# A change to a kernel

A Trainium2 kernel in Tile for eight cores. Each change is traced through the code before it is run; then its result is given, and at the end why.

## The inputs

From the reference program:

~~~python
D_MODEL = 1024
BATCH = 1
SEQ = 256
DEPTH = 1
ATT_HEADS = 8
HEAD_DIM = 64
ATT_WIDTH = ATT_HEADS * HEAD_DIM
MOBA_BLOCK = 256
MOBA_TOPK = 3
Q_CHUNK = 64
ATT_SCALE = 1.0 / math.sqrt(HEAD_DIM)
SSM_WIDTH = D_MODEL // 2
SSM_GROUP = 16
SSM_GROUPS = SSM_WIDTH // SSM_GROUP
SSM_STATE = 64
DT_MIN = 1e-3
DT_MAX = 1e-1
D_FF = 2816
N_ADA = 9
EPS = 1e-6
NEG = -1e30
IN_SPLITS = [ATT_WIDTH, 2 * ATT_WIDTH, 3 * ATT_WIDTH, 3 * ATT_WIDTH + SSM_WIDTH,
             3 * ATT_WIDTH + SSM_WIDTH + D_MODEL]
IN_COLS = 3 * ATT_WIDTH + SSM_WIDTH + 2 * D_MODEL
kernel_name = "hybrid_moba_s5_macaron_adaln"
_first_inputs = setup_float32
_narrow_inputs = setup_float32
~~~

The reference program's inputs, by name, type and shape, before any split over the cores:

~~~text
x: bfloat16 [1, 256, 1024]
c: bfloat16 [1, 1024]
w_ada: bfloat16 [1, 1024, 9216]
b_ada: bfloat16 [1, 9216]
norm_ffn1: bfloat16 [1, 1024]
w_ffn1_in: bfloat16 [1, 1024, 5632]
w_ffn1_out: bfloat16 [1, 2816, 1024]
norm_mix: bfloat16 [1, 1024]
w_in: bfloat16 [1, 1024, 4096]
lam_re: bfloat16 [1, 32, 64]
lam_im: bfloat16 [1, 32, 64]
log_dt: bfloat16 [1, 32]
ssm_b_re: bfloat16 [1, 32, 64, 16]
ssm_b_im: bfloat16 [1, 32, 64, 16]
ssm_c_re: bfloat16 [1, 32, 16, 64]
ssm_c_im: bfloat16 [1, 32, 16, 64]
ssm_d: bfloat16 [1, 512]
w_glu: bfloat16 [1, 512, 512]
b_glu: bfloat16 [1, 512]
w_br_att: bfloat16 [1, 512, 1024]
w_br_ssm: bfloat16 [1, 512, 1024]
w_out: bfloat16 [1, 1024, 1024]
norm_ffn2: bfloat16 [1, 1024]
w_ffn2_in: bfloat16 [1, 1024, 5632]
w_ffn2_out: bfloat16 [1, 2816, 1024]
norm_final: bfloat16 [1024]
~~~

## The kernel

This version passes the check below. Parts that the changes do not touch are left out, as marked.

~~~python
import contextlib
import math
import numpy as np
import concourse.bass as bass
from concourse import mybir
F32 = mybir.dt.float32
BF = mybir.dt.bfloat16
A = mybir.AluOpType
ACTF = mybir.ActivationFunctionType
X = mybir.AxisListType.X
ENG = mybir.EngineType
D = 1024
NH = 352
KD = 8
L = 4
EPS = 1e-6
NKV = 8 + 65
ALL8 = ("core_a", "core_b", "hbm")
SHARED = {"fg", "fth", "fth1", "fa1", "fu", "cm", "send", "gth", "q"}
KORD = (0, 4, 1, 5, 2, 6, 3, 7)
HID = ((0, 128), (128, 128), (256, 96))
def input_shard_spec():
# ... lines 23 to 37 left out
def _bf16(a):
    import ml_dtypes
    return np.asarray(a).astype(ml_dtypes.bfloat16)
def _own_table():
    t = np.zeros((8, 128, 9), dtype=np.float32)
    for r in range(8):
        t[r, :, r] = 1.0
        t[r, :, 8] = 2.0 ** (-(r + 1))
    return t
def _rel_table():
    p = np.arange(128)[:, None]
    k0 = np.arange(128)[None, :]
    k1 = np.arange(256)[None, :]
    ra = np.where(k0 <= p, k0 - p, -1e33)
    rb = np.where(k1 <= p + 128, k1 - (p + 128), -1e33)
    return _bf16(np.concatenate([ra, rb], axis=1).astype(np.float32))
def kernel(tc, ins, outs):
    nc = tc.nc
    PE, V, S, P, SP = nc.tensor, nc.vector, nc.scalar, nc.gpsimd, nc.sync
    out = outs[0]
    RG = [list(range(8))]
# ... lines 59 to 63 left out
    with contextlib.ExitStack() as es:
        W = es.enter_context(tc.sbuf_pool(name="w", bufs=1))
        T = es.enter_context(tc.sbuf_pool(name="tmp", bufs=3))
        psA = es.enter_context(tc.psum_pool(name="psA", bufs=3))
        psB = es.enter_context(tc.psum_pool(name="psB", bufs=2))
        psC = es.enter_context(tc.psum_pool(name="psC", bufs=2))
        psD = es.enter_context(tc.psum_pool(name="psD", bufs=1))
        cnt = [0]
        def sb(shape, dt=F32, name=None):
            cnt[0] += 1
            if name in SHARED:
                return T.tile(shape, dt, name=f"{name}_{cnt[0]}", tag=name)
            return W.tile(shape, dt, name=f"{name or 't'}_{cnt[0]}", tag=f"{name or 't'}_{cnt[0]}")
        def ps(pool, shape, dt=F32):
            cnt[0] += 1
            tag = {id(psA): "A", id(psB): "B", id(psC): "C", id(psD): "D"}[id(pool)]
            return pool.tile(shape, dt, name=f"ps{tag}_{cnt[0]}", tag=tag)
        def mm(o, l, r, start, stop):
            return PE.matmul(o, l, r, start=start, stop=stop, skip_group_check=True)
        es.enter_context(tc.manual_schedule(engines={ENG.PE, ENG.DVE, ENG.Activation, ENG.Pool, ENG.SP}))
        r0 = sb([128, 8, 2], F32, "r0")
        r1 = sb([128, 8, 3], F32, "r1")
        r2 = sb([128, 8, 4], F32, "r2")
        rE1 = [sb([128, 8, 128], BF, "rE1") for _ in range(2)]
        rE2 = [sb([128, 8, 128], BF, "rE2") for _ in range(2)]
        rE2s = [sb([128, 8, 1], F32, "rE2s") for _ in range(2)]
        rA = [sb([128, 4, 128], BF, "rA") for _ in range(2)]
# ... lines 91 to 96 left out
        rE7s = [sb([128, 8, 1], F32, "rE7s") for _ in range(2)]
        bufs = [r0, r1, r2] + rE1 + rE2 + rE2s + rA + rS + rE4 + rE5 + rE5s + rE6 + rE7 + rE7s
        c_sb = sb([128, 8], BF, "c")
        SP.dma_start(out=c_sb[:], in_=ins["c"][0].rearrange("(p k) -> p k", p=128))
        x_sb = sb([128, 2, D], BF, "x")
        for h in range(2):
            S.dma_start(out=x_sb[:, h, :], in_=ins["x"][0, h * 128:h * 128 + 128, :])
        spid = SP.partition_id()
        def wcols(w, c0, n):
            return w[0].rearrange("(k p) c -> p k c", p=128)[:, :, bass.ds(c0, n)]
        ada_src = ins["w_ada"][0].rearrange("(p k) c -> p k c", p=128)
        wad = [sb([128, 8, n], BF, "wada") for n in (256, 384, 512)]
        def load_ada(i, c0, n):
            for k in range(0, 8, 4):
                SP.dma_start(out=wad[i][:, k:k + 4, :], in_=ada_src[:, k:k + 4, bass.ds(spid * n + c0, n)])
        load_ada(0, 0, 256)
        own = sb([128, 9], F32, "own")
        def load_ffn_in(w, step):
            t = sb([128, KD, 2, NH], BF, "wfi")
            src = w[0].rearrange("(k p) (u c) -> p k u c", p=128, u=2)
            for k, n in step:
                if n == 1:
                    SP.dma_start(out=t[:, k, :, :], in_=src[:, k, :, bass.ds(spid * NH, NH)])
                else:
                    for u in range(2):
                        SP.dma_start(out=t[:, k:k + n, u, :], in_=src[:, k:k + n, u, bass.ds(spid * NH, NH)])
            return t
        def load_ffn_out(w):
            t = sb([128, 3, D], BF, "wfo")
            SP.dma_start(out=t[:, 0:2, :], in_=w[0, 0:256, :].rearrange("(k p) d -> p k d", p=128))
            SP.dma_start(out=t[0:96, 2, :], in_=w[0, 256:352, :])
            return t
        wfi1 = load_ffn_in(ins["w_ffn1_in"], [(kk, 1) for kk in KORD])
        SP.dma_start(out=own[:], in_=odram[bass.ds(spid, 1), :, :].rearrange("o p c -> p (o c)"))
        wfo1 = load_ffn_out(ins["w_ffn1_out"])
        load_ada(1, 2048, 384)
        xo_sb = sb([128, 2, 128], BF, "xo")
        SP.dma_start(out=xo_sb[:], in_=ins["x"][0].rearrange("(h p) d -> p h d", p=128)[:, :, bass.ds(spid * 128, 128)])
        win = sb([128, KD, 576], BF, "win")
        for dst, c0, n in ((64, 1536 + spid * 64, 64), (128, spid * 64, 64), (192, 512 + spid * 64, 64),
                           (256, 1024 + spid * 64, 64), (320, 2048 + spid * 128, 128), (448, 3072 + spid * 128, 128)):
            SP.dma_start(out=win[:, :, dst:dst + n], in_=wcols(ins["w_in"], c0, n))
        rel = sb([128, 384], BF, "rel")
        SP.dma_start(out=rel[:], in_=rdram[:, :])
        load_ada(2, 5120, 512)
        wglu = sb([128, 4, 512], BF, "wglu")
        for b in range(4):
            SP.dma_start(out=wglu[:, b, :], in_=ins["w_glu"][0].rearrange("(R b c) f -> b R c f", R=8, b=4)[b])
        wbra = sb([128, 4, 128], BF, "wbra")
        wbrs = sb([128, 4, 128], BF, "wbrs")
        for t, w in ((wbra, "w_br_att"), (wbrs, "w_br_ssm")):
            for b in range(4):
                SP.dma_start(out=t[:, b, :], in_=ins[w][0].rearrange("(R b c) f -> b R c f", R=8, b=4)[b])
        bglu = sb([1, 512], BF, "bglu")
        SP.dma_start(out=bglu[:], in_=ins["b_glu"][0:1, :])
        wout = sb([128, KD, 128], BF, "wout")
        SP.dma_start(out=wout[:], in_=ins["w_out"][0].rearrange("(k p) c -> p k c", p=128))
        nfb = sb([128, 128], BF, "nfb")
        SP.dma_start(out=nfb[:], in_=ins["norm_final"].rearrange("(o d) -> o d", o=1)[:, bass.ds(spid * 128, 128)].partition_broadcast(128))
        wfi2 = load_ffn_in(ins["w_ffn2_in"], ((0, 2), (2, 2), (4, 2), (6, 2)))
        wfo2 = load_ffn_out(ins["w_ffn2_out"])
        idb = sb([128, 128], BF, "idb")
        S.dma_start(out=idb[:], in_=idram[:, :])
        prm = sb([128, 6], BF, "prm")
        kv = sb([128, NKV], F32, "kv")
        tpar = sb([104, 128], BF, "tpar")
        P.dma_start(out=tpar[0:72, :], in_=ins["b_ada"][0].rearrange("(r d) -> r d", d=128))
        P.dma_start(out=tpar[72:80, :], in_=ins["norm_ffn1"][0].rearrange("(r d) -> r d", d=128))
        for g2 in range(2):
            P.dma_start(
                out=prm[64 * g2:64 * g2 + 64, 4:6],
                in_=ins["log_dt"][0:1].rearrange("o (j g) -> o g j", g=2)[:, g2, :].partition_broadcast(64),
            )
        P.dma_start(out=prm[:, 0:2], in_=ins["lam_re"][0].rearrange("(j g) p -> (g p) j", j=2))
        P.dma_start(out=prm[:, 2:4], in_=ins["lam_im"][0].rearrange("(j g) p -> (g p) j", j=2))
        P.dma_start(out=kv[:], in_=kdram[0:1, :].partition_broadcast(128))
        P.dma_start(out=tpar[96:104, :], in_=ins["norm_final"].rearrange("(r d) -> r d", d=128))
        P.dma_start(out=tpar[80:88, :], in_=ins["norm_mix"][0].rearrange("(r d) -> r d", d=128))
        P.dma_start(out=tpar[88:96, :], in_=ins["norm_ffn2"][0].rearrange("(r d) -> r d", d=128))
        b_sb = sb([128, 2, 2, 16], BF, "bsb")
        cc_sb = sb([16, 2, 2, 2, 64], BF, "ccsb")
        dcol = sb([128, 1], BF, "dcol")
        ones_b = sb([128, 512], BF, "ones_b")
        V.memset(ones_b[:], 1.0)
        dpt = ps(psD, [128, 512])
        def warm(n):
            for _ in range(n):
                mm(dpt[:], ones_b[:, 0:128], ones_b[:], True, True)
        warm(14)
        onef = sb([128, 128], F32, "onef")
        V.memset(onef[:], 1.0)
# ... lines 188 to 193 left out
        Cblk = sb([128, 2, 2, 64], BF, "Cblk")
# ... lines 195 to 197 left out
        semi = [0]
        def xch(dst, src, repeat=None, rearrange=None, sizes=None):
            sem = cc.sems[semi[0]]
            semi[0] += 1
            kw = dict(repeat=repeat) if repeat else dict(rearrange=rearrange)
            inc = cc.remote_dma_broadcast_einops(dst[:], src, remote_sem=sem, sizes=sizes, **kw)
            cc.wait_inc(sem, inc, acquire=[dst[:]])
        AG = "R p f -> S p R f"
        cth = sb([128, 8], F32, "cth")
# ... lines 207 to 220 left out
        P.tensor_tensor(rs1[:], ms1[:], half[:, 0:2], A.pow)
        def ada_part(i, nj, rbuf):
            p = ps(psC, [128, nj])
            for j in range(nj):
                for k in range(8):
                    mm(p[:, j:j + 1], wad[i][:, k, j * 128:j * 128 + 128], csl[:, k:k + 1], k == 0, k == 7)
            e = sb([128, nj], F32, "e")
            V.tensor_copy(e[:], p[:])
            xch(rbuf, e[:], repeat=AG)
# ... lines 230 to 234 left out
        P.dma_start(out=b_sb[:, 0], in_=ins["ssm_b_re"][0].rearrange("(j g) p c -> (g p) j c", j=2))
        P.dma_start(out=b_sb[:, 1], in_=ins["ssm_b_im"][0].rearrange("(j g) p c -> (g p) j c", j=2))
        P.dma_start(out=cc_sb[:, 0], in_=ins["ssm_c_re"][0].rearrange("(j g) c p -> c j g p", j=2))
        P.dma_start(out=cc_sb[:, 1], in_=ins["ssm_c_im"][0].rearrange("(j g) c p -> c j g p", j=2))
# ... lines 239 to 243 left out
        pT = sb([128, 104], F32, "pT")
# ... lines 245 to 259 left out
        MAGIC = 12582912.0
# ... lines 261 to 275 left out
        for k in KORD:
# ... lines 277 to 279 left out
            else:
                S.activation(hT[k][:], src, ACTF.Identity, scale=gs0[:, k:k + 1], bias=m0[:, k:k + 1])
        def rs_sum(recv):
            p = ps(psC, [128, 128])
            for R in range(8):
                mm(p[:], idb[:], recv[:, R, :], R == 0, R == 7)
            return p
        def send_norm(xn, gcol, rx, rsx):
            pay = sb([128, 128], BF, "pay")
            V.tensor_scalar(pay[:], xn, gcol, None, A.mult)
            xch(rx, pay[:], repeat=AG)
            sq = sb([128, 128], BF, "sq")
            S.activation(sq[:], xn, ACTF.Square)
            sp = ps(psC, [128, 1])
            mm(sp[:], sq[:], ones_b[:, 0:1], True, True)
            spay = sb([128, 1], F32, "spay")
            V.tensor_scalar(spay[:], sp[:], 1.0 / D, EPS / 8, A.mult, A.add)
            xch(rsx, spay[:], repeat=AG)
        def norm_a(rsx, std):
            ms = sb([128, 1], F32, "msr")
            V.tensor_reduce(ms[:], rsx[:, :, 0], X, A.add)
            rs = sb([128, 1], F32, "rsr")
            P.tensor_tensor(rs[:], ms[:], half[:, 0:1], A.pow)
            stdb = None
            if std:
                stdb = sb([128, 1], BF, "stdb")
                V.tensor_tensor(stdb[:], ms[:], rs[:], A.mult)
            dg = sb([128, 128], F32, "dg")
            V.tensor_scalar(dg[:], idf[:], rs[:], None, A.mult)
            return dg, stdb
        def norm_b(dgs, rbc, srow):
            dg, stdb = dgs
            bp = ps(psC, [128, 256])
            if stdb is not None:
                mm(bp[0:1, 128:256], stdb[:], idb[:], True, True)
            mm(bp[:, 0:128], onef[:], dg[:], True, True)
            if stdb is not None:
                S.copy(srow, bp[0:1, 128:256])
            S.copy(rbc, bp[:, 0:128])
        TR = sb([128, 2, 2, 2, 65], F32, "TR")
        TU = sb([128, 2, 2, 2, 65], F32, "TU")
# ... lines 321 to 323 left out
        P.tensor_scalar(TR[:, 1, 0], s65, -1.0, 0.0, A.mult, A.add)
        P.tensor_copy(TR[:, 1, 1], c65)
        P.tensor_copy(TU[:, 0, 0], c65)
        P.tensor_scalar(TU[:, 0, 1], s65, -1.0, 0.0, A.mult, A.add)
        P.tensor_copy(TU[:, 1, 0], s65)
        P.tensor_copy(TU[:, 1, 1], c65)
        ctp = ps(psC, [128, 2, 2, 16], BF)
        for ri in range(2):
            for j in range(2):
                PE.transpose(ctp[:, ri, j, :], cc_sb[:, ri, j].rearrange("c g p -> c (g p)"), idb[0:16, 0:16])
        cT = sb([128, 2, 2, 16], F32, "cT")
        V.tensor_copy(cT[:], ctp[:])
        for j in range(2):
            for g2 in range(2):
                hp = slice(64 * g2, 64 * g2 + 64)
                c0 = 16 * (2 * j + g2)
                P.tensor_copy(Cblk[hp, 0, j, c0:c0 + 16], cT[hp, 0, j])
                P.tensor_scalar(Cblk[hp, 1, j, c0:c0 + 16], cT[hp, 1, j], -1.0, 0.0, A.mult, A.add)
        gu1 = [ps(psA, [128, 2, 256]) for _ in HID]
        for k in KORD:
            for i, (o, n) in enumerate(HID):
                for u in range(2):
                    mm(gu1[i][:n, u, :], wfi1[:, k, u, o:o + n], hT[k][:], k == 0 and u == 0, k == KD - 1)
        ar = sb([128, 2, 8], F32, "ar")
        ai = sb([128, 2, 8], F32, "ai")
# ... lines 349 to 367 left out
        tm = [sb([128, 2, 16], F32, "tm") for _ in range(2)]
        fre = q3[:].unsqueeze(2).broadcast_to([128, 2, 16])
        fim = q5[:].unsqueeze(2).broadcast_to([128, 2, 16])
        V.tensor_tensor(tm[0][:], b_sb[:, 0], fre, A.mult)
# ... lines 372 to 376 left out
        def cmul(out_re, out_im, ure, uim, are, aim, neg_im):
            shp = [128, 2, 4, 16]
            ub = [u.unsqueeze(2).broadcast_to(shp) for u in (ure, uim)]
            ab = [a.unsqueeze(3).broadcast_to(shp) for a in (are, aim)]
            t = [sb(shp, F32, f"cmul{i}") for i in range(4)]
            V.tensor_tensor(t[0][:], ub[0], ab[0], A.mult)
            V.tensor_tensor(t[1][:], ub[1], ab[1], A.mult)
            V.tensor_tensor(t[2][:], ub[0], ab[1], A.mult)
            V.tensor_tensor(t[3][:], ub[1], ab[0], A.mult)
            V.tensor_tensor(out_re, t[0][:], t[1][:], A.subtract)
            if neg_im:
                V.scalar_tensor_tensor(out_im, t[2][:].rearrange("p a b c -> p (a b c)"), -1.0, t[3][:].rearrange("p a b c -> p (a b c)"), A.mult, A.subtract)
            else:
                V.tensor_tensor(out_im, t[2][:], t[3][:], A.add)
        Gc = sb([128, 2, 2, 4, 16], BF, "Gc")
        cmul(Gc[:, 0], Gc[:, 1], bb[:, 0], bb[:, 1], ar[:, :, 0:4], ai[:, :, 0:4], False)
        for j in range(2):
            for g2 in range(2):
                hp = slice(64 * g2, 64 * g2 + 64)
                c0 = 16 * (2 * j + g2)
                P.tensor_copy(Gblk[hp, :, j, 0:4, c0:c0 + 16], Gc[hp, :, j])
        d0 = sb([128, 2, 2, 33], F32, "d0")
        for ri in range(2):
            V.tensor_copy(d0[:, ri], mag[:, :, 7:8].broadcast_to([128, 2, 33]))
        V.memset(d0[:, :, :, 0:1], 0.0)
        x0T = sb([128, 256], F32, "x0T")
        x1 = [sb([128, 128], F32, "x1") for _ in range(2)]
        ada1 = sb([128, 24], F32, "ada1")
        acts = [sb([128, 3, 128], BF, "act") for _ in range(2)]
        def evac(send, yps):
            S.copy(send[:, 0:4, :], yps[0][:])
            V.tensor_copy(send[:, 4:8, :], yps[1][:])
        for h in range(2):
            hs = slice(h * 128, h * 128 + 128)
            for i, (o, n) in enumerate(HID):
                th = sb([128, 128], BF, "fth1")
                S.activation(th[:n], gu1[i][:n, 0, hs], ACTF.Silu)
                V.tensor_tensor(acts[h][:n, i, :], th[:n], gu1[i][:n, 1, hs], A.mult)
        warm(1)
        ada_part(1, 3, r1)
        for h in range(2):
            send = sb([128, 8, 128], BF, "send")
            yps = []
            for mh in range(2):
                yp = ps(psB, [128, 4, 128])
                yps.append(yp)
                for m4 in range(4):
                    m = mh * 4 + m4
                    for i, (o, n) in enumerate(HID):
                        mm(yp[:, m4, :], wfo1[:n, i, m * 128:m * 128 + 128], acts[h][:n, i, :], i == 0, i == 2)
            evac(send, yps)
            xch(rE1[h], send[:], rearrange="R p S f -> S p R f")
        dum = sb([1, 1], F32, "dum")
        S.activation(dum[:], hpi[0:1, :], ACTF.Exp)
        tp = ps(psC, [128, 256], BF)
        for h in range(2):
            PE.transpose(tp[:, h * 128:h * 128 + 128], xo_sb[:, h, :], idb[:])
        S.copy(x0T[:], tp[:])
        nown = sb([128, 3], F32, "nown")
        ntm = sb([128, 3, 8], F32, "ntm")
        ohb = own[:, 0:8].unsqueeze(1)
        V.tensor_tensor(ntm[:], pT[:, 80:104].rearrange("p (n k) -> p n k", k=8), ohb.broadcast_to([128, 3, 8]), A.mult)
        V.tensor_reduce(nown[:], ntm[:], X, A.add)
        V.tensor_tensor(ada1[:], r1[:].rearrange("p r j -> p (r j)"), pT[:, 16:40], A.add)
        a1t = sb([128, 3, 8], F32, "a1t")
        a1o = sb([128, 3], F32, "a1o")
        V.tensor_tensor(a1t[:], ada1[:].rearrange("p (v k) -> p v k", k=8), ohb.broadcast_to([128, 3, 8]), A.mult)
        sh2b = sb([128, 8], BF, "sh2b")
        V.tensor_copy(sh2b[:], ada1[:, 8:16])
        V.tensor_reduce(a1o[:], a1t[:], X, A.add)
        gt1 = sb([128, 1], F32, "gt1")
        V.tensor_scalar(gt1[:], a1o[:, 0:1], 0.5, None, A.mult)
        gsc2 = sb([128, 1], F32, "gsc2")
        V.scalar_tensor_tensor(gsc2[:], a1o[:, 2:3], 1.0, nown[:, 0:1], A.add, A.mult)
        zin = [sb([128, 4, 33], F32, "zin") for _ in range(2)]
        z = [sb([128, 4, 33], F32, "z") for _ in range(2)]
        V.memset(zin[0][:, :, 0:1], 0.0)
        rbc2 = sb([128, 256], F32, "rbc2")
        srow2 = [sb([1, 128], BF, "srow") for _ in range(2)]
        qT = [sb([64, 128], BF, "qT") for _ in range(2)]
        kT = sb([64, 256], BF, "kT")
        vt = sb([128, 2, 64], BF, "vt")
        u2 = [sb([128, 2, 32], BF, "u2") for _ in range(2)]
        gth = [sb([128, 2, 128], BF, "gthm") for _ in range(2)]
        tsg = [sb([128, 128], F32, "tsg") for _ in range(2)]
        gr = [sb([128, 2, 128], BF, "gr") for _ in range(2)]
        shr = sb([1, 256], BF, "shr")
        shc = sb([128, 3], F32, "shc")
        st = [dict(), dict()]
        def rb(h):
            return rbc2[:, h * 128:h * 128 + 128]
        def mix_x1(h):
            p = rs_sum(rE1[h])
            V.scalar_tensor_tensor(x1[h][:], p[:], gt1[:], x0T[:, h * 128:h * 128 + 128], A.mult, A.add)
            send_norm(x1[h][:], gsc2[:], rE2[h], rE2s[h])
        def shift2():
            p = ps(psB, [1, 192])
            for k in range(KD):
                mm(p[:], sh2b[:, k:k + 1], win[:, k, 64:256], k == 0, k == KD - 1)
            S.copy(shr[:, 64:256], p[:])
            S.copy(shr[:, 0:64], p[:, 0:64])
            pc = ps(psB, [128, 3])
            for j, (c0, n) in enumerate(((256, 64), (320, 128), (448, 128))):
                for k in range(KD):
                    mm(pc[:n, j:j + 1], win[:, k, c0:c0 + n], sh2b[:, k:k + 1], k == 0, k == KD - 1)
            V.tensor_copy(shc[0:64, 0:1], pc[0:64, 0:1])
            V.tensor_scalar(shc[:, 1:3], pc[:, 1:3], 0.5, None, A.mult)
        def mA(h):
            X2 = rE2[h]
            up = ps(psA, [128, 128])
            for k in range(KD):
                mm(up[:], win[:, k, 0:128], X2[:, k, :], k == 0, False)
            dgs = norm_a(rE2s[h], True)
            qk = ps(psA, [128, 128])
            st[h]["qk"] = qk
            for k in range(KD):
                mm(qk[:], win[:, k, 128:256], X2[:, k, :], k == 0, False)
            vp = ps(psC, [128, 64])
            for k in range(KD):
                mm(vp[:], X2[:, k, :], win[:, k, 256:320], k == 0, k == KD - 1)
            norm_b(dgs, rb(h), srow2[h][:])
            mm(up[:], shr[:, 0:128], srow2[h][:], False, True)
            mm(qk[:], shr[:, 128:256], srow2[h][:], False, True)
            for ip in range(2):
                hp = slice(64 * ip, 64 * ip + 64)
                V.tensor_tensor(
                    u2[h][hp],
                    up[hp].rearrange("p (m q i) -> p i q m", q=2, i=2)[:, ip],
                    rb(h)[hp].rearrange("p (m q i) -> p i q m", q=2, i=2)[:, ip],
                    A.mult,
                )
            S.copy(vt[:, h, :], vp[:])
        def mB(h):
            wp = ps(psB, [128, 4, 32])
            for ri in range(2):
                for j in range(2):
                    for q in range(2):
                        mm(wp[:, ri * 2 + j, :], WinT[:, q, ri, j, :], u2[h][:, q, :], q == 0, q == 1)
            Pm = sb([128, 2, 4, 32], F32, "Pm")
            lo = 32 * h
            V.tensor_tensor(
                Pm[:], wp[:].unsqueeze(1).broadcast_to([128, 2, 4, 32]),
                TR[:, :, :, :, 1 + lo:33 + lo].rearrange("p a r j m -> p a (r j) m"), A.mult)
            V.tensor_tensor(zin[h][:, :, 1:33].rearrange("p (a j) m -> p a j m", a=2), Pm[:, :, 0:2, :], Pm[:, :, 2:4, :], A.add)
            V.tensor_tensor_scan(
                z[h][:].rearrange("p a m -> p (a m)"), d0[:].rearrange("p r j m -> p (r j m)"),
                zin[h][:].rearrange("p a m -> p (a m)"), 0.0, A.mult, A.add)
            if h == 0:
                V.tensor_copy(zin[1][:, :, 0:1], z[0][:, :, 32:33])
            Qm = sb([128, 2, 4, 32], F32, "Qm")
            V.tensor_tensor(
                Qm[:], z[h][:, :, 0:32].unsqueeze(1).broadcast_to([128, 2, 4, 32]),
                TU[:, :, :, :, lo:32 + lo].rearrange("p a r j m -> p a (r j) m"), A.mult)
            Xs = sb([128, 2, 2, 32], BF, "Xs")
            V.tensor_tensor(Xs[:], Qm[:, :, 0:2, :], Qm[:, :, 2:4, :], A.add)
            st[h]["Xs"] = Xs
        def mC(h):
            qk = st[h]["qk"]
            gp = ps(psA, [128, 2, 128])
            for g in range(2):
                for k in range(KD):
                    mm(gp[:, g], win[:, k, 320 + 128 * g:448 + 128 * g], rE2[h][:, k, :], k == 0, k == KD - 1)
            V.scalar_tensor_tensor(qT[h][:], qk[0:64], 0.125, rb(h)[0:64], A.mult, A.mult)
            V.tensor_tensor(kT[:, h * 128:h * 128 + 128], qk[64:128], rb(h)[64:128], A.mult)
            V.tensor_tensor(gr[h][:], gp[:], rb(h).unsqueeze(1).broadcast_to([128, 2, 128]), A.mult)
        def mD(h):
            nk = 128 * (h + 1)
            Xs = st[h]["Xs"]
            sp = ps(psB, [128, 256])
            mm(sp[:, :nk], qT[h][:], kT[:, :nk], True, True)
            yp = ps(psC, [128, 2, 32])
            for qi in range(2):
                for qs in range(qi + 1):
                    mm(yp[:, qi, :], Dm[:, qi - qs, :], u2[h][:, qs, :], qs == 0, False)
                for ri in range(2):
                    for j in range(2):
                        mm(yp[:, qi, :], CAblk[:, ri, j, 2 * qi:2 * qi + 2, :].rearrange("p s c -> p (s c)"), Xs[:, ri, j, :],
                           False, ri == 1 and j == 1)
            ypf = yp[:].rearrange("p q m -> p (q m)")
            g1 = sb([128, 64], F32, "g1")
            S.activation(g1[:], ypf, ACTF.Square)
            sc = sb([128, 256], F32, "sc")
            rl = rel[:, 0:128] if h == 0 else rel[:, 128:384]
            V.scalar_tensor_tensor(sc[:, :nk], rl, own[:, 8:9], sp[:, :nk], A.mult, A.add)
            g2 = sb([128, 64], F32, "g2")
            V.tensor_scalar(g2[:], g1[:], 0.044715, 1.0, A.mult, A.add)
            nmx = sb([128, 1], F32, "nmx")
            V.tensor_reduce(nmx[:], sc[:, :nk], X, A.max, negate=True)
            g3 = sb([128, 64], F32, "g3")
            V.tensor_tensor(g3[:], g2[:], ypf, A.mult)
            g4 = sb([128, 64], F32, "g4")
            S.activation(g4[:], g3[:], ACTF.Tanh, scale=math.sqrt(2 / math.pi))
            pr = sb([128, 256], BF, "pr")
            sm = sb([128, 1], F32, "sm")
            S.activation(pr[:, :nk], sc[:, :nk], ACTF.Exp, bias=nmx[:], accum_out=sm[:])
            yg = sb([128, 64], BF, "yg")
            V.scalar_tensor_tensor(yg[:], g4[:], 1.0, ypf, A.add, A.mult)
            xch(rS[h], yg[:], repeat="R (b c) f -> S (R c) b f", sizes={"c": 16})
            V.reciprocal(sm[:], sm[:])
            pn = sb([128, 256], BF, "pn")
            V.scalar_tensor_tensor(pn[:, :nk], pr[:, :nk], sm[:], rbc2[:, :nk], A.mult, A.mult)
            st[h]["pn"] = pn
        def mE(h):
            nk = 128 * (h + 1)
            pn = st[h]["pn"]
            pt = ps(psB, [128, 256], BF)
            for kb in range(h + 1):
                PE.transpose(pt[:, kb * 128:kb * 128 + 128], pn[:, kb * 128:kb * 128 + 128], idb[:])
            pts = sb([128, 256], BF, "pts")
            V.tensor_copy(pts[:, :nk], pt[:, :nk])
            yt = ps(psC, [64, 128])
            for kb in range(h + 1):
                mm(yt[:], vt[:, kb, :], pts[:, kb * 128:kb * 128 + 128], kb == 0, kb == h)
            ya = sb([64, 128], BF, "ya")
            S.activation(ya[:], yt[:], ACTF.Identity, bias=shc[0:64, 0:1])
            xch(rA[h], ya[:], repeat="R (b c) f -> S (R c) b f", sizes={"c": 16})
            for g in range(2):
                S.activation(gth[h][:, g], gr[h][:, g], ACTF.Tanh, scale=0.5, bias=shc[:, 1 + g:2 + g])
            P.tensor_scalar(tsg[h][:], gth[h][:, 1], 1.0, 1.0, A.mult, A.add)
        bgl2 = sb([1, 4, 8, 16], BF, "bgl2")
        wglu2 = sb([128, 4, 4, 128], BF, "wglu2")
        def glu_perm(ts):
            for t in ts:
                P.tensor_copy(
                    wglu2[:, :, t, :].rearrange("p b (R c) -> p b R c", R=8),
                    wglu[:].rearrange("p b (R t c) -> p t b R c", R=8, t=4)[:, t])
        def mix_merge(h):
            rSv = rS[h][:].rearrange("p (i b) f -> p b i f", i=2)
            zt = sb([128, 4, 128], BF, "zt")
            ys = sb([128, 4, 2, 64], BF, "ys")
            for m2 in range(2):
                zp = ps(psB, [128, 2, 128])
                for mi in range(2):
                    mt = 2 * m2 + mi
                    mm(zp[:, mi, :], bgl2[:, mt].rearrange("o R c -> o (R c)"), ones_b[0:1, 0:128], True, False)
                    for b in range(4):
                        mm(zp[:, mi, :], wglu2[:, b, mt, :], rSv[:, b], False, b == 3)
                S.activation(zt[:, 2 * m2:2 * m2 + 2], zp[:], ACTF.Tanh, scale=0.25)
            ap_ = ps(psA, [128, 128])
            for b in range(4):
                mm(ap_[:], wbra[:, b, :], rA[h][:, b, :], b == 0, b == 3)
            for b in range(4):
                V.scalar_tensor_tensor(
                    ys[:, b], zt[:, b, :].rearrange("p (i f) -> p i f", i=2), 1.0, rSv[:, b], A.add, A.mult)
            sp_ = ps(psA, [128, 2, 2, 32])
            for b in range(4):
                mm(sp_[:].rearrange("p i q m -> p (i q m)"), wbrs[:, b, :], ys[:, b].rearrange("p i f -> p (i f)"), b == 0, b == 3)
            ma = sb([128, 128], F32, "ma")
            V.scalar_tensor_tensor(ma[:], gth[h][:, 0], 1.0, ap_[:], A.add, A.mult)
            msx = sb([128, 32, 2, 2], F32, "msx")
            V.tensor_tensor(
                msx[:].rearrange("p m q i -> p i q m"),
                sp_[:], tsg[h][:].rearrange("p (m q i) -> p i q m", q=2, i=2), A.mult)
            mg = sb([128, 128], BF, "mg")
            V.scalar_tensor_tensor(mg[:], ma[:], 4.0, msx[:].rearrange("p m q i -> p (m q i)"), A.mult, A.add)
            xch(rE4[h], mg[:], repeat=AG)
        x2 = [sb([128, 128], F32, "x2") for _ in range(2)]
        x2t = [sb([128, 128], F32, "x2t") for _ in range(2)]
        def mix_out(h):
            p = ps(psC, [128, 128])
            for k in range(KD):
                mm(p[:], wout[:, k, :], rE4[h][:, k, :], k == 0, k == KD - 1)
            V.scalar_tensor_tensor(x2[h][:], p[:], gt2[:], x1[h][:], A.mult, A.add)
            send_norm(x2[h][:], gsc3[:], rE5[h], rE5s[h])
        rbc3 = [sb([128, 128], F32, "rbc3") for _ in range(2)]
        shc3 = sb([128, 6], F32, "shc3")
        def shift3():
            pc = ps(psC, [128, 6])
            for i, (o, n) in enumerate(HID):
                for u in range(2):
                    for k in range(KD):
                        mm(pc[:n, 3 * u + i:3 * u + i + 1], wfi2[:, k, u, o:o + n], sh3b[:, k:k + 1], k == 0, k == KD - 1)
            for u in range(2):
                V.tensor_copy(shc3[:, 3 * u:3 * u + 2], pc[:, 3 * u:3 * u + 2])
                V.tensor_copy(shc3[0:96, 3 * u + 2:3 * u + 3], pc[0:96, 3 * u + 2:3 * u + 3])
        act2 = [sb([128, 3, 128], BF, "act2") for _ in range(2)]
        def ffn2_in(h):
            dgs = None
            gus = []
            for i, (o, n) in enumerate(HID):
                gu = ps(psA, [128, 2, 128])
                gus.append(gu)
                for u in range(2):
                    for k in range(KD):
                        mm(gu[:n, u, :], wfi2[:, k, u, o:o + n], rE5[h][:, k, :], k == 0 and u == 0, k == KD - 1)
                if i == 0:
                    dgs = norm_a(rE5s[h], False)
                if i == 1:
                    norm_b(dgs, rbc3[h][:], None)
            for i, (o, n) in enumerate(HID):
                g = sb([128, 2, 128], BF, "fg")
                V.tensor_tensor(g[:n], gus[i][:n], rbc3[h][:n].unsqueeze(1).broadcast_to([n, 2, 128]), A.mult)
                th = sb([128, 128], BF, "fth")
                S.activation(th[:n], g[:n, 0], ACTF.Silu, bias=shc3[:n, i:i + 1])
                V.scalar_tensor_tensor(act2[h][:n, i, :], g[:n, 1], shc3[:n, 3 + i:4 + i], th[:n], A.add, A.mult)
        def ffn2_out(h):
            send = sb([128, 8, 128], BF, "send")
            yps = []
            for mh in range(2):
                yp = ps(psB, [128, 4, 128])
                yps.append(yp)
                for i, (o, n) in enumerate(HID):
                    mm(yp[:].rearrange("p s f -> p (s f)"), act2[h][:n, i, :], wfo2[:n, i, mh * 512:mh * 512 + 512], i == 0, i == 2)
            evac(send, yps)
            xch(rE6[h], send[:], rearrange="R p S f -> S p R f")
        gt3b = sb([128, 128], F32, "gt3b")
        def final_send(h):
# ... lines 684 to 692 left out
            spay = sb([128, 1], F32, "spay3")
            S.activation(sq[:], x3[:], ACTF.Square, accum_out=spay[:])
            xch(rE7s[h], spay[:], repeat=AG)
        def final_out(h):
            t = sb([128, 1], F32, "ssr")
            V.tensor_reduce(t[:], rE7s[h][:, :, 0], X, A.add)
            ms = sb([128, 1], F32, "msr")
            V.tensor_scalar(ms[:], t[:], 1.0 / D, EPS, A.mult, A.add)
            rs = sb([128, 1], F32, "rsr")
            P.tensor_tensor(rs[:], ms[:], half[:, 0:1], A.pow)
            o = sb([128, 8, 128], BF, "send")
            V.tensor_scalar(o[:, 0:5], rE7[h][:, 0:5], rs[:, 0:1], None, A.mult)
            S.activation(o[:, 5:8], rE7[h][:, 5:8], ACTF.Copy, scale=rs[:, 0:1])
            SP.dma_start(out=out[0, h * 128:h * 128 + 128, :], in_=o[:].rearrange("p r f -> p (r f)"))
        warm(2)
        mix_x1(0)
        mix_x1(1)
        CAc = sb([128, 2, 2, 4, 16], BF, "CAc")
        cmul(CAc[:, 0], CAc[:, 1].rearrange("p a b c -> p (a b c)"), cT[:, 0], cT[:, 1], ar[:, :, 4:8], ai[:, :, 4:8], True)
        for j in range(2):
            for g2 in range(2):
                hp = slice(64 * g2, 64 * g2 + 64)
                c0 = 16 * (2 * j + g2)
                P.tensor_copy(CAblk[hp, :, j, :, c0:c0 + 16], CAc[hp, :, j])
        wtp = ps(psB, [128, 2, 2, 2, 128], BF)
        for q in range(2):
            for ri in range(2):
                for j in range(2):
                    PE.transpose(wtp[:, q, ri, j, :], Gblk[:, ri, j, 2 * q:2 * q + 2, :].rearrange("p s c -> p (s c)"), idb[:])
        WinT = sb([128, 2, 2, 2, 128], BF, "WinT")
        V.tensor_copy(WinT[:], wtp[:])
        dps = ps(psC, [128, 4, 64])
        for bi, s0 in enumerate((3, 2, 1, 0)):
            n = 0
            for ri in range(2):
                for j in range(2):
                    mm(dps[:, bi, :], Gblk[:, ri, j, s0:s0 + 2, :].rearrange("p s c -> p (s c)"), Cblk[:, ri, j, :], n == 0, n == 3)
                    n += 1
        Dm = sb([128, 2, 128], BF, "Dm")
        dcf = sb([128, 1], F32, "dcf")
        V.tensor_copy(dcf[:], dcol[:])
        V.scalar_tensor_tensor(Dm[:, 0, :], idf[:], dcf[:], dps[:, 0:2, :].rearrange("p a b -> p (a b)"), A.mult, A.add)
        V.tensor_copy(Dm[:, 1, :], dps[:, 2:4, :].rearrange("p a b -> p (a b)"))
        V.tensor_copy(win[:, :, 0:64], win[:, :, 64:128])
        shift2()
        mA(0)
        mB(0)
        mC(0)
        mA(1)
        mD(0)
        mB(1)
        mE(0)
        glu_perm((0, 1))
        V.tensor_scalar(bgl2[:], bglu[:].rearrange("o (R b c) -> o b R c", R=8, b=4), 2.0, None, A.mult)
        mC(1)
        mD(1)
        S.activation(dum[:], hpi[0:1, :], ACTF.Silu)
        glu_perm((2, 3))
        ada_part(2, 4, r2)
        mE(1)
        ada2 = sb([128, 32], F32, "ada2")
        V.tensor_tensor(ada2[:], r2[:].rearrange("p r j -> p (r j)"), pT[:, 40:72], A.add)
        a2t = sb([128, 4, 8], F32, "a2t")
        a2o = sb([128, 4], F32, "a2o")
        sh3b = sb([128, 8], BF, "sh3b")
        V.tensor_tensor(a2t[:], ada2[:].rearrange("p (v k) -> p v k", k=8), ohb.broadcast_to([128, 4, 8]), A.mult)
        V.tensor_copy(sh3b[:], ada2[:, 8:16])
        V.tensor_reduce(a2o[:], a2t[:], X, A.add)
        gt2 = sb([128, 1], F32, "gt2")
        V.tensor_scalar(gt2[:], a2o[:, 0:1], 0.125, None, A.mult)
        gsc3 = sb([128, 1], F32, "gsc3")
        V.scalar_tensor_tensor(gsc3[:], a2o[:, 2:3], 1.0, nown[:, 1:2], A.add, A.mult)
        dg3 = sb([128, 128], F32, "dg3")
        V.tensor_scalar(dg3[:], idf[:], a2o[:, 3:4], 0.5, A.mult, A.mult)
        mix_merge(0)
        mix_merge(1)
        shift3()
        mix_out(0)
        mix_out(1)
        gtp = ps(psC, [128, 128])
        mm(gtp[:], onef[:], dg3[:], True, True)
        S.copy(gt3b[:], gtp[:])
        ffn2_in(0)
        ffn2_in(1)
        ffn2_out(0)
        ffn2_out(1)
        for h in range(2):
            xtp = ps(psC, [128, 128])
            mm(xtp[:], x2[h][:], idf[:], True, True)
            S.copy(x2t[h][:], xtp[:])
        warm(2)
        final_send(0)
        final_send(1)
# ... lines 786 to 788 left out
~~~

## The check

Each version is built for the chip and then run in the instruction-level simulator with its race detector on. The run must end, and the outputs must be finite and agree with the reference within bounds. A version can fail by a data race, a semaphore race, a deadlock, NaN or inf, wrong values, a read of memory that it has not written, or a refusal by the build. The simulator fills memory that was never written with NaN and refuses most reads of bytes that still belong to an earlier tile. Tile gives a tile its slot at its first write; tiles of one tag take their slots in the order in which the code first writes them, while other ready work may be reordered; a deadlock over slots is found when the kernel is built.

## Change 1, to the kernel above

~~~diff
--- before.py
+++ after.py
@@ -106,10 +106,10 @@
             return w[0].rearrange("(k p) c -> p k c", p=128)[:, :, bass.ds(c0, n)]
         ada_src = ins["w_ada"][0].rearrange("(p k) c -> p k c", p=128)
         wad = [sb([128, 8, n], BF, "wada") for n in (256, 384, 512)]
-        def load_ada(i, c0, n):
-            for k in range(0, 8, 4):
-                SP.dma_start(out=wad[i][:, k:k + 4, :], in_=ada_src[:, k:k + 4, bass.ds(spid * n + c0, n)])
-        load_ada(0, 0, 256)
+        def load_ada(i, c0, n, step):
+            for k in range(0, 8, step):
+                SP.dma_start(out=wad[i][:, k:k + step, :], in_=ada_src[:, k:k + step, bass.ds(spid * n + c0, n)])
+        load_ada(0, 0, 256, 4)
         own = sb([128, 9], F32, "own")
         def load_ffn_in(w, step):
             t = sb([128, KD, 2, NH], BF, "wfi")
@@ -123,22 +123,27 @@
             return t
         def load_ffn_out(w):
             t = sb([128, 3, D], BF, "wfo")
-            SP.dma_start(out=t[:, 0:2, :], in_=w[0, 0:256, :].rearrange("(k p) d -> p k d", p=128))
+            SP.dma_start(out=t[:, 0, :], in_=w[0, 0:128, :])
+            SP.dma_start(out=t[:, 1, :], in_=w[0, 128:256, :])
             SP.dma_start(out=t[0:96, 2, :], in_=w[0, 256:352, :])
             return t
         wfi1 = load_ffn_in(ins["w_ffn1_in"], [(kk, 1) for kk in KORD])
         SP.dma_start(out=own[:], in_=odram[bass.ds(spid, 1), :, :].rearrange("o p c -> p (o c)"))
         wfo1 = load_ffn_out(ins["w_ffn1_out"])
-        load_ada(1, 2048, 384)
+        load_ada(1, 2048, 384, 2)
         xo_sb = sb([128, 2, 128], BF, "xo")
         SP.dma_start(out=xo_sb[:], in_=ins["x"][0].rearrange("(h p) d -> p h d", p=128)[:, :, bass.ds(spid * 128, 128)])
         win = sb([128, KD, 576], BF, "win")
         for dst, c0, n in ((64, 1536 + spid * 64, 64), (128, spid * 64, 64), (192, 512 + spid * 64, 64),
                            (256, 1024 + spid * 64, 64), (320, 2048 + spid * 128, 128), (448, 3072 + spid * 128, 128)):
-            SP.dma_start(out=win[:, :, dst:dst + n], in_=wcols(ins["w_in"], c0, n))
+            if n == 64:
+                SP.dma_start(out=win[:, :, dst:dst + n], in_=wcols(ins["w_in"], c0, n))
+            else:
+                for k in range(0, 8, 4):
+                    SP.dma_start(out=win[:, k:k + 4, dst:dst + n], in_=wcols(ins["w_in"], c0, n)[:, k:k + 4])
         rel = sb([128, 384], BF, "rel")
         SP.dma_start(out=rel[:], in_=rdram[:, :])
-        load_ada(2, 5120, 512)
+        load_ada(2, 5120, 512, 2)
         wglu = sb([128, 4, 512], BF, "wglu")
         for b in range(4):
             SP.dma_start(out=wglu[:, b, :], in_=ins["w_glu"][0].rearrange("(R b c) f -> b R c f", R=8, b=4)[b])
@@ -150,10 +155,11 @@
         bglu = sb([1, 512], BF, "bglu")
         SP.dma_start(out=bglu[:], in_=ins["b_glu"][0:1, :])
         wout = sb([128, KD, 128], BF, "wout")
-        SP.dma_start(out=wout[:], in_=ins["w_out"][0].rearrange("(k p) c -> p k c", p=128))
+        for k in range(0, 8, 4):
+            SP.dma_start(out=wout[:, k:k + 4], in_=ins["w_out"][0].rearrange("(k p) c -> p k c", p=128)[:, k:k + 4])
         nfb = sb([128, 128], BF, "nfb")
         SP.dma_start(out=nfb[:], in_=ins["norm_final"].rearrange("(o d) -> o d", o=1)[:, bass.ds(spid * 128, 128)].partition_broadcast(128))
-        wfi2 = load_ffn_in(ins["w_ffn2_in"], ((0, 2), (2, 2), (4, 2), (6, 2)))
+        wfi2 = load_ffn_in(ins["w_ffn2_in"], [(kk, 1) for kk in range(8)])
         wfo2 = load_ffn_out(ins["w_ffn2_out"])
         idb = sb([128, 128], BF, "idb")
         S.dma_start(out=idb[:], in_=idram[:, :])
@@ -306,9 +312,9 @@
                 V.tensor_tensor(stdb[:], ms[:], rs[:], A.mult)
             dg = sb([128, 128], F32, "dg")
             V.tensor_scalar(dg[:], idf[:], rs[:], None, A.mult)
-            return dg, stdb
+            return dg, stdb, rs
         def norm_b(dgs, rbc, srow):
-            dg, stdb = dgs
+            dg, stdb, _ = dgs
             bp = ps(psC, [128, 256])
             if stdb is not None:
                 mm(bp[0:1, 128:256], stdb[:], idb[:], True, True)
@@ -327,18 +333,6 @@
         P.tensor_scalar(TU[:, 0, 1], s65, -1.0, 0.0, A.mult, A.add)
         P.tensor_copy(TU[:, 1, 0], s65)
         P.tensor_copy(TU[:, 1, 1], c65)
-        ctp = ps(psC, [128, 2, 2, 16], BF)
-        for ri in range(2):
-            for j in range(2):
-                PE.transpose(ctp[:, ri, j, :], cc_sb[:, ri, j].rearrange("c g p -> c (g p)"), idb[0:16, 0:16])
-        cT = sb([128, 2, 2, 16], F32, "cT")
-        V.tensor_copy(cT[:], ctp[:])
-        for j in range(2):
-            for g2 in range(2):
-                hp = slice(64 * g2, 64 * g2 + 64)
-                c0 = 16 * (2 * j + g2)
-                P.tensor_copy(Cblk[hp, 0, j, c0:c0 + 16], cT[hp, 0, j])
-                P.tensor_scalar(Cblk[hp, 1, j, c0:c0 + 16], cT[hp, 1, j], -1.0, 0.0, A.mult, A.add)
         gu1 = [ps(psA, [128, 2, 256]) for _ in HID]
         for k in KORD:
             for i, (o, n) in enumerate(HID):
@@ -399,6 +393,18 @@
         for ri in range(2):
             V.tensor_copy(d0[:, ri], mag[:, :, 7:8].broadcast_to([128, 2, 33]))
         V.memset(d0[:, :, :, 0:1], 0.0)
+        ctp = ps(psC, [128, 2, 2, 16], BF)
+        for ri in range(2):
+            for j in range(2):
+                PE.transpose(ctp[:, ri, j, :], cc_sb[:, ri, j].rearrange("c g p -> c (g p)"), idb[0:16, 0:16])
+        cT = sb([128, 2, 2, 16], F32, "cT")
+        V.tensor_copy(cT[:], ctp[:])
+        for j in range(2):
+            for g2 in range(2):
+                hp = slice(64 * g2, 64 * g2 + 64)
+                c0 = 16 * (2 * j + g2)
+                P.tensor_copy(Cblk[hp, 0, j, c0:c0 + 16], cT[hp, 0, j])
+                P.tensor_scalar(Cblk[hp, 1, j, c0:c0 + 16], cT[hp, 1, j], -1.0, 0.0, A.mult, A.add)
         x0T = sb([128, 256], F32, "x0T")
         x1 = [sb([128, 128], F32, "x1") for _ in range(2)]
         ada1 = sb([128, 24], F32, "ada1")
@@ -424,6 +430,23 @@
                     m = mh * 4 + m4
                     for i, (o, n) in enumerate(HID):
                         mm(yp[:, m4, :], wfo1[:n, i, m * 128:m * 128 + 128], acts[h][:n, i, :], i == 0, i == 2)
+            if h == 1:
+                nown = sb([128, 3], F32, "nown")
+                ntm = sb([128, 3, 8], F32, "ntm")
+                ohb = own[:, 0:8].unsqueeze(1)
+                V.tensor_tensor(ntm[:], pT[:, 80:104].rearrange("p (n k) -> p n k", k=8), ohb.broadcast_to([128, 3, 8]), A.mult)
+                V.tensor_reduce(nown[:], ntm[:], X, A.add)
+                V.tensor_tensor(ada1[:], r1[:].rearrange("p r j -> p (r j)"), pT[:, 16:40], A.add)
+                a1t = sb([128, 3, 8], F32, "a1t")
+                a1o = sb([128, 3], F32, "a1o")
+                V.tensor_tensor(a1t[:], ada1[:].rearrange("p (v k) -> p v k", k=8), ohb.broadcast_to([128, 3, 8]), A.mult)
+                sh2b = sb([128, 8], BF, "sh2b")
+                V.tensor_copy(sh2b[:], ada1[:, 8:16])
+                V.tensor_reduce(a1o[:], a1t[:], X, A.add)
+                gt1 = sb([128, 1], F32, "gt1")
+                V.tensor_scalar(gt1[:], a1o[:, 0:1], 0.5, None, A.mult)
+                gsc2 = sb([128, 1], F32, "gsc2")
+                V.scalar_tensor_tensor(gsc2[:], a1o[:, 2:3], 1.0, nown[:, 0:1], A.add, A.mult)
             evac(send, yps)
             xch(rE1[h], send[:], rearrange="R p S f -> S p R f")
         dum = sb([1, 1], F32, "dum")
@@ -432,22 +455,6 @@
         for h in range(2):
             PE.transpose(tp[:, h * 128:h * 128 + 128], xo_sb[:, h, :], idb[:])
         S.copy(x0T[:], tp[:])
-        nown = sb([128, 3], F32, "nown")
-        ntm = sb([128, 3, 8], F32, "ntm")
-        ohb = own[:, 0:8].unsqueeze(1)
-        V.tensor_tensor(ntm[:], pT[:, 80:104].rearrange("p (n k) -> p n k", k=8), ohb.broadcast_to([128, 3, 8]), A.mult)
-        V.tensor_reduce(nown[:], ntm[:], X, A.add)
-        V.tensor_tensor(ada1[:], r1[:].rearrange("p r j -> p (r j)"), pT[:, 16:40], A.add)
-        a1t = sb([128, 3, 8], F32, "a1t")
-        a1o = sb([128, 3], F32, "a1o")
-        V.tensor_tensor(a1t[:], ada1[:].rearrange("p (v k) -> p v k", k=8), ohb.broadcast_to([128, 3, 8]), A.mult)
-        sh2b = sb([128, 8], BF, "sh2b")
-        V.tensor_copy(sh2b[:], ada1[:, 8:16])
-        V.tensor_reduce(a1o[:], a1t[:], X, A.add)
-        gt1 = sb([128, 1], F32, "gt1")
-        V.tensor_scalar(gt1[:], a1o[:, 0:1], 0.5, None, A.mult)
-        gsc2 = sb([128, 1], F32, "gsc2")
-        V.scalar_tensor_tensor(gsc2[:], a1o[:, 2:3], 1.0, nown[:, 0:1], A.add, A.mult)
         zin = [sb([128, 4, 33], F32, "zin") for _ in range(2)]
         z = [sb([128, 4, 33], F32, "z") for _ in range(2)]
         V.memset(zin[0][:, :, 0:1], 0.0)
@@ -481,6 +488,9 @@
                     mm(pc[:n, j:j + 1], win[:, k, c0:c0 + n], sh2b[:, k:k + 1], k == 0, k == KD - 1)
             V.tensor_copy(shc[0:64, 0:1], pc[0:64, 0:1])
             V.tensor_scalar(shc[:, 1:3], pc[:, 1:3], 0.5, None, A.mult)
+        def gate(h, g):
+            for k in range(KD):
+                mm(st[h]["gp"][:, g], win[:, k, 320 + 128 * g:448 + 128 * g], rE2[h][:, k, :], k == 0, k == KD - 1)
         def mA(h):
             X2 = rE2[h]
             up = ps(psA, [128, 128])
@@ -488,15 +498,17 @@
                 mm(up[:], win[:, k, 0:128], X2[:, k, :], k == 0, False)
             dgs = norm_a(rE2s[h], True)
             qk = ps(psA, [128, 128])
-            st[h]["qk"] = qk
             for k in range(KD):
                 mm(qk[:], win[:, k, 128:256], X2[:, k, :], k == 0, False)
             vp = ps(psC, [128, 64])
             for k in range(KD):
                 mm(vp[:], X2[:, k, :], win[:, k, 256:320], k == 0, k == KD - 1)
             norm_b(dgs, rb(h), srow2[h][:])
+            st[h]["gp"] = ps(psA, [128, 2, 128])
+            gate(h, 0)
             mm(up[:], shr[:, 0:128], srow2[h][:], False, True)
             mm(qk[:], shr[:, 128:256], srow2[h][:], False, True)
+            gate(h, 1)
             for ip in range(2):
                 hp = slice(64 * ip, 64 * ip + 64)
                 V.tensor_tensor(
@@ -505,7 +517,12 @@
                     rb(h)[hp].rearrange("p (m q i) -> p i q m", q=2, i=2)[:, ip],
                     A.mult,
                 )
-            S.copy(vt[:, h, :], vp[:])
+            V.tensor_tensor(kT[:, h * 128:h * 128 + 128], qk[64:128], rb(h)[64:128], A.mult)
+            S.activation(vt[:, h, :], vp[:], ACTF.Copy, scale=dgs[2][:])
+            rsq = sb([128, 1], F32, "rsq")
+            st[h]["rsq"] = rsq
+            S.activation(rsq[:], dgs[2][:], ACTF.Copy, scale=0.125)
+            S.copy(qT[h][:], qk[0:64])
         def mB(h):
             wp = ps(psB, [128, 4, 32])
             for ri in range(2):
@@ -531,14 +548,7 @@
             V.tensor_tensor(Xs[:], Qm[:, :, 0:2, :], Qm[:, :, 2:4, :], A.add)
             st[h]["Xs"] = Xs
         def mC(h):
-            qk = st[h]["qk"]
-            gp = ps(psA, [128, 2, 128])
-            for g in range(2):
-                for k in range(KD):
-                    mm(gp[:, g], win[:, k, 320 + 128 * g:448 + 128 * g], rE2[h][:, k, :], k == 0, k == KD - 1)
-            V.scalar_tensor_tensor(qT[h][:], qk[0:64], 0.125, rb(h)[0:64], A.mult, A.mult)
-            V.tensor_tensor(kT[:, h * 128:h * 128 + 128], qk[64:128], rb(h)[64:128], A.mult)
-            V.tensor_tensor(gr[h][:], gp[:], rb(h).unsqueeze(1).broadcast_to([128, 2, 128]), A.mult)
+            V.tensor_tensor(gr[h][:], st[h]["gp"][:], rb(h).unsqueeze(1).broadcast_to([128, 2, 128]), A.mult)
         def mD(h):
             nk = 128 * (h + 1)
             Xs = st[h]["Xs"]
@@ -557,7 +567,7 @@
             S.activation(g1[:], ypf, ACTF.Square)
             sc = sb([128, 256], F32, "sc")
             rl = rel[:, 0:128] if h == 0 else rel[:, 128:384]
-            V.scalar_tensor_tensor(sc[:, :nk], rl, own[:, 8:9], sp[:, :nk], A.mult, A.add)
+            V.scalar_tensor_tensor(sc[:, :nk], sp[:, :nk], st[h]["rsq"][:], rl, A.mult, A.add)
             g2 = sb([128, 64], F32, "g2")
             V.tensor_scalar(g2[:], g1[:], 0.044715, 1.0, A.mult, A.add)
             nmx = sb([128, 1], F32, "nmx")
@@ -574,7 +584,7 @@
             xch(rS[h], yg[:], repeat="R (b c) f -> S (R c) b f", sizes={"c": 16})
             V.reciprocal(sm[:], sm[:])
             pn = sb([128, 256], BF, "pn")
-            V.scalar_tensor_tensor(pn[:, :nk], pr[:, :nk], sm[:], rbc2[:, :nk], A.mult, A.mult)
+            V.tensor_scalar(pn[:, :nk], pr[:, :nk], sm[:], None, A.mult)
             st[h]["pn"] = pn
         def mE(h):
             nk = 128 * (h + 1)
@@ -583,7 +593,7 @@
             for kb in range(h + 1):
                 PE.transpose(pt[:, kb * 128:kb * 128 + 128], pn[:, kb * 128:kb * 128 + 128], idb[:])
             pts = sb([128, 256], BF, "pts")
-            V.tensor_copy(pts[:, :nk], pt[:, :nk])
+            S.copy(pts[:, :nk], pt[:, :nk])
             yt = ps(psC, [64, 128])
             for kb in range(h + 1):
                 mm(yt[:], vt[:, kb, :], pts[:, kb * 128:kb * 128 + 128], kb == 0, kb == h)
@@ -706,7 +716,9 @@
             SP.dma_start(out=out[0, h * 128:h * 128 + 128, :], in_=o[:].rearrange("p r f -> p (r f)"))
         warm(2)
         mix_x1(0)
+        warm(1)
         mix_x1(1)
+        warm(2)
         CAc = sb([128, 2, 2, 4, 16], BF, "CAc")
         cmul(CAc[:, 0], CAc[:, 1].rearrange("p a b c -> p (a b c)"), cT[:, 0], cT[:, 1], ar[:, :, 4:8], ai[:, :, 4:8], True)
         for j in range(2):
@@ -734,22 +746,30 @@
         V.scalar_tensor_tensor(Dm[:, 0, :], idf[:], dcf[:], dps[:, 0:2, :].rearrange("p a b -> p (a b)"), A.mult, A.add)
         V.tensor_copy(Dm[:, 1, :], dps[:, 2:4, :].rearrange("p a b -> p (a b)"))
         V.tensor_copy(win[:, :, 0:64], win[:, :, 64:128])
+        V.tensor_scalar(rel[:], rel[:], own[:, 8:9], None, A.mult)
         shift2()
         mA(0)
         mB(0)
         mC(0)
+        warm(1)
         mA(1)
+        warm(1)
         mD(0)
+        warm(1)
         mB(1)
+        warm(1)
         mE(0)
         glu_perm((0, 1))
         V.tensor_scalar(bgl2[:], bglu[:].rearrange("o (R b c) -> o b R c", R=8, b=4), 2.0, None, A.mult)
+        ada_part(2, 4, r2)
+        warm(2)
+        mD(1)
         mC(1)
-        mD(1)
         S.activation(dum[:], hpi[0:1, :], ACTF.Silu)
         glu_perm((2, 3))
-        ada_part(2, 4, r2)
+        warm(2)
         mE(1)
+        warm(3)
         ada2 = sb([128, 32], F32, "ada2")
         V.tensor_tensor(ada2[:], r2[:].rearrange("p r j -> p (r j)"), pT[:, 40:72], A.add)
         a2t = sb([128, 4, 8], F32, "a2t")
@@ -767,8 +787,10 @@
         mix_merge(0)
         mix_merge(1)
         shift3()
+        warm(1)
         mix_out(0)
         mix_out(1)
+        warm(3)
         gtp = ps(psC, [128, 128])
         mm(gtp[:], onef[:], dg3[:], True, True)
         S.copy(gt3b[:], gtp[:])
@@ -776,6 +798,7 @@
         ffn2_in(1)
         ffn2_out(0)
         ffn2_out(1)
+        warm(2)
         for h in range(2):
             xtp = ps(psC, [128, 128])
             mm(xtp[:], x2[h][:], idf[:], True, True)
~~~

### Trace

Step 1. Hunks in order.
- `load_ada` gets a `step`; wad[1] and wad[2] load in four pieces of two k, wad[0] stays at two of four.
- `load_ffn_out` splits rows 0:256 into two transfers; win's 128-wide columns, `wout` and `wfi2` split by k.
- `norm_a` returns `rs` as a third item and `norm_b` unpacks three.
- `ctp`/`cT`/`Cblk` move below `d0`: tag C.
- The `nown`…`gsc2` block moves into `if h == 1:` before `evac`.
- `gate` is new; `gp` (tag A) is first written in mA; `kT`, `qT`, `vt` are written in mA; `rsq` is new.
- mC shrinks to `gr`; mD uses `rsq` and no longer `rbc2`; the `pts` copy moves to ScalarE.
- `rel` is scaled in place; `warm` calls are added; `ada_part(2, …)` and `mD(1)` move ahead of `mC(1)`.

Step 2. Do the DMA pieces cover the same bytes? wad[1]: k = 0, 2, 4, 6, each `k:k + 2` on both sides, so 0..7. wad[2] is the same with n = 512. wfo: `t[:, 0, :]` takes rows 0:128, `t[:, 1, :]` rows 128:256, and `t[0:96, 2, :]` the rest; under the old `(k p) d -> p k d`, row 128k+p went to [p, k], which is identical. win: `n` is a plain integer, so three entries plus v at 256 (n = 64) take the first branch. The entries at 320 and 448 take k = 0 and 4, source [128, 4, 128] against destination [128, 4, 128]. wout is the same. wfi2 takes the `n == 1` branch for k = 0..7, the form wfi1 already has. Every byte still has exactly one writer.

Step 3. `ctp` move. Who reads `cT` or `Cblk` before the new place? The printed readers are `cmul(CAc…)` and the `dps` matmuls, both after `mix_x1(1)`. Lines 349 to 367 and 372 to 376 are left out; they lie in the crossed span. The printed use of that span is `q3`, `q5`, `ar`, `ai`, `bb`; nothing printed there names `cT`.
For slots: tag C has two. `ctp` is now written after the gu1 matmuls and before `ada_part(1)`'s `p`. The PE transposes wait only for `cc_sb` (a DMA) and an earlier C tile's reader; VectorE's `cT` copy comes after `d0` and waits only for those transposes. No earlier VectorE instruction shown waits for a later PE one. On Pool the Cblk copies now follow the Gblk copies, with disjoint data.

Step 4. The block inside `h == 1`. Does it read before a write? `ada1` is allocated above the loop; `own` and `pT` are filled earlier; `r1` is filled by `ada_part(1, 3, r1)`, called before the loop. The names remain locals of `kernel`, and `ohb` and `nown` are used only later. Could VectorE stall for ever on `r1`? VectorE now waits for all cores' r1 sends before evacuating yps[1] of h = 1. Each core's r1 send needs `V.tensor_copy(e[:], p[:])`, earlier on VectorE, and PE matmuls earlier on PE. Nothing in the send depends on evac(1), so all eight cores send. The psB tiles of h = 1 simply stay live longer: two slots, both held by h = 1, and the next B tile comes after evac. This costs time, not progress.

Step 5. mA and tag A (three slots). mA(0): up, qk, gp take the three, after gu1's three were read by the Silu and mult instructions. mA(1): up(1) needs up(0)'s readers, the two u2 products. qk(1) needs `kT` on VectorE and `S.copy(qT…)`, both in mA(0). gp(1) needs `gr[0]`, in mC(0), which is issued before mA(1). VectorE reaches gr[0] through mB(0), whose `wp` matmuls precede mA(1) on PE. So no cycle. ap_ of mix_merge(0) follows up(1)'s readers; sp_ follows qk(1)'s, the next ap_ gp(1)'s, through mC(1), which stands before mix_merge in the code.

Step 6. Accumulation bits. `gate(h, 0)` opens with k == 0 and closes at 7; then up and qk get their last, non-start matmul; then `gate(h, 1)` starts. Does its start clear anything still open? The Trainium skill says a start clears the bits of its own 2 KiB bank on the quadrants written, and keeps the data. gp is one bank by itself; gp[:, 0] is already complete. up and qk sit in other banks, so their bits stay set. All sums survive.

Step 7. Inner order of mA for tag C: vp, then bp, two slots. bp's predecessor by two is dps, read by the Dm instructions already issued. ScalarE order: srow copy, rbc copy, vt, rsq, qT. PE's last up and qk matmuls need only the srow copy; qT needs qk's last matmul. vt needs `dgs[2]`, written by Pool before `dg`. There is no circular wait.

Step 8. Arithmetic. `dg` is the diagonal of rs and `rbc` is ones times it, so rs is indexed by token on partitions. Old score: (0.125·rs_q·q)·(rs_k·k) + rel·own. New: qT is raw, kT is scaled by rb, and `sp * rsq + rl` with rsq = 0.125·rs. sp's partition is the query, since qT is the stationary operand; h selects matching rows. `rel` is multiplied once by own[:, 8] = 2^-(r+1), an exact power of two; -1e33 scaled down stays far inside bf16 range. Both halves of rel are scaled once, before mD(0).
Values: formerly pr·sm·rs_key against vp; now pr·sm against vp·rs with rs on vt's token partition. `ya` still adds shc once. Equal up to rounding.

Step 9. Operand legality. `sc`: one PSUM tensor, one SBUF tensor, a [128, 1] fp32 pointer, all starting at partition 0. `kT`: PSUM and SBUF at 64, as moved. `S.activation(…, ACTF.Copy, scale=dgs[2][:])` has the form that final_out uses. `pts` reads bf16 from PSUM on ScalarE; the Trainium skill allows reads of any dtype there. No narrow PSUM write is added.

Step 10. kT and qT have a bank reader each on VectorE and ScalarE. Is this a collision? kT reads partitions 64..127, qT 0..63: different quadrants, which the Trainium skill measured as clean, and Tile orders same-bank pairs of two engines within one tile anyway.

Step 11. The tail order. `ada_part(2)` runs before mD(1), so exchange indices swap between r2 and rS[1]. The number of `xch` calls is unchanged and every core swaps alike; each semaphore index still serves one call. C order becomes yp(0), yt(0), p, yp(1), yt(1), each waiting on earlier readers. mD(1) needs qT[1] and kT from mA(1), Xs from mB(1) and rsq, all written earlier. mE(1) needs gr[1], written by mC(1) just before. mE(0) needs gr[0] from mC(0).

Step 12. `warm` rewrites `dpt`, the only tile of psD, on PE alone; it is never read in the printed lines. Banks remain 3+2+2+1 = 8. SBUF grows by two [128, 1] tiles.

Step 13. final_send and the cc setup are left out, and none of their printed inputs changed. No fault was found. The riskiest access is gp(1)'s first write in mA(1), closed by `gr[0]` in mC(0), which stands before mA(1). The forecast is that the version would pass.

Verdict before the run: it passes the check (chance of passing: 88 in 100).

### Result

The version passed the check.

## Why change 1 passed

A near version deadlocked:

~~~text
concourse.bass_interp.DeadlockException: Deadlock detected!
Tile psA_224_947 (needed by I-948, InstMatmult from kernel.py::82) is waiting for a slot of tag 'A' of pool 'psA' (bufs=3); all of that tag's slots are held by psA_210_862, psA_216_907, psA_221_924.
If the tiles on a line above must be live at the same time, raise bufs= for their tag or give some of them another tag.
Core 0, ins I-949, InstMatmult from kernel.py::82 deadlocked waiting for instruction I-948, InstMatmult from kernel.py::82 to start in instruction I-949
Core 0, ins I-950, InstMatmult from kernel.py::82 deadlocked waiting for instruction I-949, InstMatmult from kernel.py::82 to start in instruction I-950
~~~

From that version to this one:

~~~diff
--- before.py
+++ after.py
@@ -751,9 +751,9 @@
         mA(0)
         mB(0)
+        mC(0)
         warm(1)
         mA(1)
         warm(1)
         mD(0)
-        mC(0)
         warm(1)
         mB(1)
~~~

The tightest place is tag A, which has three slots. In `mA(0)` the tiles up, qk and gp take all of them. In `mA(1)` gp(1) needs the slot of gp(0), whose only reader is `V.tensor_tensor(gr[h][:], st[h]["gp"][:], ...)` in `mC(0)`. This version calls `mC(0)` before `mA(1)`, so that read is ahead on VectorE and depends only on instructions issued before `mA(1)`: the gp(0) matmuls and the ScalarE copy into `rb(0)`.

The near version called `mC(0)` after `mA(1)` and `mD(0)`. On PE, `gate(1, 0)` stood before the last up(1) and qk(1) matmuls. VectorE had to finish the u2 products and `kT` of `mA(1)`, which need those matmuls, before reaching gr[0]. PE waited for gr[0], and VectorE waited for PE.

The message agrees. Counting the tile numbers, up(1) is 5 before qk(1) and 8 before gp(1), so psA_216, psA_221 and psA_224 are those three; psA_210 is gp(0), 6 before up(1). I-948 is then the first gp(1) matmul, and I-949 and I-950 queue behind it.

The deciding rule comes from code and message: a slot is reused only after its old tile's last read, and under the manual schedule each engine keeps the code's order.

On a chip. No chip run of this version is shown, and a pass in the simulator leaves that open.

The trace in hindsight. The forecast was right. Step 5 decided it: gp(1) waits for `gr[0]`, issued in `mC(0)` ahead of `mA(1)`, and step 13 named that as the riskiest access. The near version's deadlock confirms the choice.

Step 4 is false at "The psB tiles of h = 1 simply stay live longer": both slots do belong to h = 1, but `S.copy(send[:, 0:4, :], yps[0][:])` runs on ScalarE, so only yps[1] waits longer for VectorE. Its conclusion of no deadlock stands.

Step 7 is false at "need only the srow copy": the last up and qk matmuls also read `shr`, written in `shift2()`, and on PE they stand behind `gate(h, 0)`, which waits for gp's slot. Its dps predecessor holds for `mA(0)` only; in `mA(1)` the tile two before bp is bp(0). Its conclusion stands because `mC(0)` comes before `mA(1)`.

Step 3 leans partly on left-out lines and said so; the pass settles that doubt for the check. The result also settles the score and value rearrangement of step 8.

To carry over. When a PSUM tile's allocation moves earlier than its reader's call, list the tiles of that tag in write order. For each reuse, check that the old tile's last read stands, on its own engine's queue, before anything that needs matmuls issued after the new tile's first write.
